# A change to a kernel

A Trainium2 kernel in raw Bass. Each change is traced through the code before it is run; then its result is given, and at the end why.

## The inputs

From the reference program:

~~~python
D_MODEL = 2048
BATCH = 1
SEQ = 256
DEPTH = 1
GLA_HEADS = 4
GLA_DK = 256
GLA_DV = 512
GLA_GATE_RANK = 16
GLA_GATE_TEMP = 16.0
GLA_CHUNK = 64
DSA_HEADS = 16
DSA_HEAD_DIM = 128
IDX_HEADS = 16
IDX_DIM = 64
DSA_TOPK = 256
DSA_QBLOCK = 128
MEM_LEN = 256
XATTN_HEADS = 4
XATTN_HEAD_DIM = D_MODEL // XATTN_HEADS
PEER_HEADS = 8
PEER_NKEYS = 128
PEER_NEXPERTS = PEER_NKEYS * PEER_NKEYS
PEER_KEY_DIM = 256
PEER_HALF = PEER_KEY_DIM // 2
PEER_TOPK = 16
PEER_BLOCK = 64
ROPE_THETA = 10000.0
RMS_EPS = 1e-6
IN_WIDTHS = (
    GLA_HEADS * GLA_DK,
    GLA_HEADS * GLA_DK,
    GLA_HEADS * GLA_DV,
    GLA_HEADS * GLA_DV,
    GLA_GATE_RANK,
    DSA_HEADS * DSA_HEAD_DIM,
    DSA_HEAD_DIM,
    DSA_HEAD_DIM,
    IDX_HEADS * IDX_DIM,
    IDX_DIM,
    IDX_HEADS,
    D_MODEL,
    D_MODEL,
)
IN_DIM = sum(IN_WIDTHS)
kernel_name = "hybrid_gla_dsa_peer_block"
_drawn_inputs = setup_inputs
def setup_inputs(seed: int = 0) -> dict:
    key = jax.random.key(seed)
    ks = jax.random.split(key, 24)
    f32 = jnp.float32
    D = D_MODEL
    L = DEPTH
    def nrm(k, shape, scale):
        return jax.random.normal(k, shape, f32) * scale
    def gain(k, shape):
        return 1.0 + 0.02 * jax.random.normal(k, shape, f32)
    return {
        "x": nrm(ks[0], (BATCH, SEQ, D), 1.0),
        "mem": nrm(ks[1], (BATCH, MEM_LEN, D), 1.0),
        "positions": jnp.broadcast_to(jnp.arange(SEQ, dtype=jnp.int32), (BATCH, SEQ)),
        "norm_mix_g": gain(ks[2], (L, D)),
        "w_in": nrm(ks[3], (L, D, IN_DIM), D ** -0.5),
        "gla_gate_w2": nrm(ks[4], (L, GLA_GATE_RANK, GLA_HEADS * GLA_DK), GLA_GATE_RANK ** -0.5),
        "gla_gate_b": nrm(ks[5], (L, GLA_HEADS * GLA_DK), 0.1),
        "gla_head_norm_g": gain(ks[6], (L, GLA_HEADS, GLA_DV)),
        "w_proj_gla": nrm(ks[7], (L, GLA_HEADS * GLA_DV, D), (GLA_HEADS * GLA_DV) ** -0.5),
        "w_proj_dsa": nrm(ks[8], (L, DSA_HEADS * DSA_HEAD_DIM, D), (DSA_HEADS * DSA_HEAD_DIM) ** -0.5),
        "w_out": nrm(ks[9], (L, D, D), D ** -0.5),
        "norm_x_g": gain(ks[10], (L, D)),
        "norm_mem_g": gain(ks[11], (L, D)),
        "w_xq": nrm(ks[12], (L, D, XATTN_HEADS * XATTN_HEAD_DIM), D ** -0.5),
        "w_xk": nrm(ks[13], (L, D, XATTN_HEADS * XATTN_HEAD_DIM), D ** -0.5),
        "w_xv": nrm(ks[14], (L, D, XATTN_HEADS * XATTN_HEAD_DIM), D ** -0.5),
        "w_xo": nrm(ks[15], (L, XATTN_HEADS * XATTN_HEAD_DIM, D), (XATTN_HEADS * XATTN_HEAD_DIM) ** -0.5),
        "norm_ffn_g": gain(ks[16], (L, D)),
        "peer_wq": nrm(ks[17], (L, D, PEER_HEADS * PEER_KEY_DIM), D ** -0.5),
        "peer_sub_keys": nrm(ks[18], (L, PEER_HEADS, 2, PEER_NKEYS, PEER_HALF), PEER_HALF ** -0.5),
        "peer_u": nrm(ks[19], (L, PEER_NEXPERTS, D), D ** -0.5),
        "peer_v": nrm(ks[20], (L, PEER_NEXPERTS, D), 0.5),
        "norm_final_g": gain(ks[21], (D,)),
    }
def setup_inputs(seed=0):
    import zlib
    import numpy as np
    out = dict(_drawn_inputs(seed))
    spreads = {}
    factors = {'gla_head_norm_g': 2.787,
     'norm_x_g': 4.819,
     'norm_mem_g': 3.886,
     'norm_final_g': 7.622,
     'norm_ffn_g': 5.867}
    for name, (base, spread) in spreads.items():
        noise = np.random.default_rng([zlib.crc32(name.encode()), seed]).standard_normal(out[name].shape)
        drawn = base * np.exp(spread * noise) if base else spread * noise
        out[name] = jnp.asarray(drawn.astype(out[name].dtype))
    for name, factor in factors.items():
        out[name] = (out[name] * factor).astype(out[name].dtype)
    return out
~~~

## The kernel

This version passes the check below. Parts that the changes do not touch are left out, as marked.

~~~python
from contextlib import ExitStack, contextmanager
import numpy as np
import concourse.bass as bass
from concourse import mybir
F32 = mybir.dt.float32
F32R = mybir.dt.float32r
I32 = mybir.dt.int32
U32 = mybir.dt.uint32
ALU = mybir.AluOpType
ACT = mybir.ActivationFunctionType
AX = mybir.AxisListType
P = 128
T = 256
TT = T // P
D = 2048
KT = D // P
CH = 256
UQ = 4
UK = KT // UQ
EPS = 1e-6
GLA_H, DK, DV, RANK = 4, 256, 512, 16
GATE_TEMP = 16.0
DSA_H, DH, IDX_H, IDX_D = 16, 128, 16, 64
TOPK = min(256, T // 4)
XH, XD = 4, D // 4
PEER_H, NKEYS, PTOP = 8, 128, 16
GROUPS = TT * PEER_H
# ... lines 28 to 33 stand in the diff
for _name, _w in (("g_q", GLA_H * DK), ("g_k", GLA_H * DK), ("g_v", GLA_H * DV), ("g_r", GLA_H * DV), ("g_low", RANK),
                  ("d_q", DSA_H * DH), ("d_k", DH), ("d_v", DH), ("i_q", IDX_H * IDX_D), ("i_k", IDX_D), ("i_w", IDX_H),
                  ("gate_a", D), ("gate_b", D)):
    COL[_name] = _at
    _at += _w
IN_DIM = _at
IQ = 0
DQ = IQ + 2
GB = DQ + 4
GL = GB + 8
GA = GL + 12
XK = GA + 8
WO = XK + 4
XV = WO + 4
XQ = XV + 4
XO = XQ + 4
PQ = XO + 4
END = PQ + 4
LEVELS = (64, 32, 16, 8, 4, 2, 1)
C_IDENT = 0
C_MASK = P
C_COLS = C_MASK + P * len(LEVELS)
C_IOTA = C_COLS + 8
C_END = C_IOTA + NKEYS
INV_D, SGN_D, INV_I, SGN_I, EPSC = range(C_COLS, C_COLS + 5)
G_MIX, G_X, G_MEM, G_FFN, G_HEAD, G_BIAS, G_ROWS = 0, 16, 32, 48, 64, 80, 88
TWO_PI_1 = 6.28125
TWO_PI_2 = 0.00193500518798828125
TWO_PI_3 = 2 * np.pi - TWO_PI_1 - TWO_PI_2
ROUND = 1.5 * 2.0 ** 23
PI = 3.1415925
HIDDEN = -1.0e38
TAKEN = -3.0e38
NEG = -1.0e30
def constants():
    c = np.zeros((P, C_END), np.float32)
    c[:, C_IDENT:C_IDENT + P] = np.eye(P, dtype=np.float32)
    j, i = np.arange(P)[:, None], np.arange(P)[None, :]
    for n, m in enumerate(LEVELS):
        c[:, C_MASK + n * P:C_MASK + (n + 1) * P] = (j // (2 * m) == i // (2 * m)) & (j % (2 * m) < m) & (i % (2 * m) >= m)
# ... lines 74 to 79 left out
    c[:, C_IOTA:] = np.arange(NKEYS, dtype=np.float32)
    return c
class Chain:
    def __init__(self, eng, sem, apart):
        self.eng, self.sem, self.apart, self.base, self.n = eng, sem, apart, 0, 0
    def __call__(self, ins):
        ins.then_inc(self.sem, 1)
        self.n += 1
        self.apart(self.sem, self.base + self.n)
# ... lines 89 to 109 left out
def hybrid_block(nc, a):
    ctx = ExitStack()
    sems = {}
    def sem(name):
        if name not in sems:
            sems[name] = ctx.enter_context(nc.semaphore(name))
        return sems[name]
    base = (nc.sbuf_base + 63) // 64 * 64
    K = 1024
    def sb(name, shape, at, dt=F32):
        return nc.alloc_sbuf_tensor_at("b_" + name, [P] + list(shape), dt, offset=base + int(at))[:]
    RAW, HI, LO, ACTV, ATTN, HT, SCR, MRG, WRK, SML = (0, 32 * K, 48 * K, 64 * K, 96 * K, 128 * K, 144 * K, 160 * K,
# ... lines 122 to 177 left out
    sims = sb("sims", [GROUPS, 2, NKEYS], SCR)
    R = MRG + 4 * K
    sc = sb("sc", [2, NKEYS], R)
    sc2 = sb("sc2", [2, NKEYS], R + K)
    cand = sb("cand", [PTOP, PTOP], R + 2 * K)
    cand2 = sb("cand2", [PTOP, PTOP], R + 3 * K)
    u_ring = sb("u_ring", [RING, D], ACTV)
    spread = sb("spread", [T, NKEYS], RAW)
    row_hot = sb("row_hot", [RING, NKEYS], MRG)
    col_hot = sb("col_hot", [SPREAD, NKEYS], MRG + 8 * K)
    e_hi = sb("e_hi", [2, BATCH, T], MRG, F32R)
    e_lo = sb("e_lo", [2, BATCH, T], MRG + 8 * K, F32R)
    v_raw = sb("v_raw", [4, VCOLS], HT)
    v_hi = sb("v_hi", [2, VCOLS], SCR, F32R)
    v_lo = sb("v_lo", [2, VCOLS], SCR + 8 * K, F32R)
    gfin = sb("gfin", [D], HT)
    consts = sb("consts", [C_END], SML)
    s1 = SML + 4 * ((C_END + 7) // 8 * 8)
    ones = sb("ones", [T], s1)
    gains = sb("gains", [G_ROWS], s1 + K)
    g_low = sb("g_low", [T], s1 + K + 384)
    rstd = sb("rstd", [T], s1 + 2 * K + 384)
    masked = sb("masked", [TT, P], s1 + 3 * K + 384)
    sg = sb("sg", [2, 2, T], s1 + 4 * K + 384)
    gain_rows = sb("gain_rows", [P], s1 + 4 * K + 384)
    w2 = sb("w2", [GLA_H * DK], WRK + 11.5 * K)
    isel_all = sb("isel_all", [2, GROUPS * PTOP], s1 + 4 * K + 384)
    w_all = sb("w_all", [GROUPS * PTOP], s1 + 6 * K + 384)
    turned = sb("turned", [3, T], SML + 4 * C_MASK)
    onehot = sb("onehot", [PTOP, PTOP], s1)
    idx_all = sb("idx_all", [GROUPS * PTOP], s1 + K + 384, U32)
    gates_all = sb("gates_all", [GROUPS * PTOP], s1 + 2 * K + 384)
    s0 = s1 + 3 * K + 384
    tv = sb("tv", [2, PTOP], s0)
    ti = sb("ti", [2, PTOP], s0 + 128, U32)
    tif = sb("tif", [2, PTOP], s0 + 256)
    cv = sb("cv", [PTOP], s0 + 384)
    ci = sb("ci", [PTOP], s0 + 448, U32)
    cpart = sb("cpart", [2, PTOP], s0 + 512, U32)
    cpartf = sb("cpartf", [2, PTOP], s0 + 640)
    s2 = s1 + 8 * K + 384
    negmax = sb("negmax", [8], s2)
    psums = sb("psums", [8], s2 + 32)
    prec = sb("prec", [8], s2 + 64)
    gsum = sb("gsum", [8], s2 + 96)
    stat = sb("stat", [8], s2 + 128)
# ... lines 224 to 229 stand in the diff
    def const(n):
        return consts[:, n:n + 1]
    def mask(n):
        return consts[:, C_MASK + n * P:C_MASK + (n + 1) * P]
    bank = [nc.alloc_psum_tensor(f"bank{n}", [P, 512], F32)[:] for n in range(8)]
    proj = [bank[c].rearrange("p (n t) -> p n t", n=2) for c in range(2)]
    w_landed = [sem(f"w_landed{s}") for s in range(2 * UQ)]
    w_high = sem("w_high")
    w_split = sem("w_split")
    units_used = sem("units_used")
    bank_free = [sem(f"bank_free{c}") for c in range(2)]
    def unit(p, c, q=0):
        return 8 * p + 4 * c + q
    def halves(x, m):
        return x.rearrange("p a (n s m) -> p (a n) s m", s=2, m=m)
    def load_pair(sp, apart, p, sources):
        for c, (w, col) in enumerate(sources):
            rows = w.rearrange("(q k p) n -> q p k n", q=UQ, p=P)
            for q in range(UQ):
                apart(w_split, unit(p, c, q) - 2 * UQ + 1)
                sp.dma_start(raw[:, UQ * c + q], rows[q][:, :, bass.ds(col, CH)]).then_inc(w_landed[UQ * c + q], 16)
    def split_high(act, p, c):
        for q in range(UQ):
            act.wait_ge(w_landed[UQ * c + q], p * 16 + 16)
            wait(act, units_used, unit(p, c, q) - UQ + 1)
            act.activation(w_hi[:, q], raw[:, UQ * c + q], ACT.Copy).then_inc(w_high, 1)
    def split_low(dve, p, c):
        for q in range(UQ):
            dve.wait_ge(w_high, unit(p, c, q) + 1)
            dve.tensor_tensor(w_lo[:, q], raw[:, UQ * c + q], w_hi[:, q].bitcast(F32), ALU.subtract).then_inc(w_split, 1)
    def multiply(pe, p, c, hi, lo, tokens_out=False):
        wait(pe, bank_free[c], p)
        for q in range(UQ):
            pe.wait_ge(w_split, unit(p, c, q) + 1)
            for n in range(2):
                for k in range(UK):
                    kt = UK * q + k
                    for t, (x, w) in enumerate(((hi, w_hi), (lo, w_hi), (hi, w_lo))):
                        if tokens_out:
# ... lines 269 to 296 left out
    def squared(eng, tag, q):
# ... lines 298 to 300 left out
        elif q % 2:
# ... lines 302 to 342 left out
    TURNED = ("x", "mem")
    def turn_in(pe, tag, src, steps=range(8)):
        before = nth(TURNED, tag, 8)
        for j in steps:
            wait(pe, sem("copied_in"), before + j - 3 if j > 3 else 0)
# ... lines 348 to 352 left out
    def copy_in(act, tag, dst, steps=range(8)):
        before = nth(TURNED, tag, 8)
        for j in steps:
            act.wait_ge(sem("turned_in"), before + j + 1)
# ... lines 357 to 374 left out
    def _(sp):
        apart = Apart(sp, w_split)
        sp.dma_start(xN, a["x"][0].rearrange("(t p) d -> p t d", p=P)).then_inc(sem("x_landed"), 16)
        sp.wait_ge(sem("x_landed"), 16)
        for i in range(2):
            load_pair(sp, apart, IQ + i, [(w_in, COL["i_q"] + (2 * i + c) * CH) for c in range(2)])
        def stream(first, lo, hi, w, col=0):
            with sp.Fori(lo, hi) as i:
                load_pair(sp, apart, first + i, [(w, i * 2 * CH + col + c * CH) for c in range(2)])
        def gated(first, gate, w):
            with sp.Fori(0, 4) as i:
                load_pair(sp, apart, i * 2 + first, [(w_in, i * 2 * CH + COL[gate] + c * CH) for c in range(2)])
                load_pair(sp, apart, i * 2 + first + 1, [(w, i * 2 * CH + c * CH) for c in range(2)])
        stream(DQ, 0, 4, w_in, COL["d_q"])
        gated(GB, "gate_b", square("w_proj_dsa"))
        with sp.Fori(0, GLA_H) as h:
            load_pair(sp, apart, h * 3 + GL, [(w_in, h * DK + COL[n]) for n in ("g_q", "g_k")])
            load_pair(sp, apart, h * 3 + GL + 1, [(w_in, h * DV + COL["g_v"] + c * CH) for c in range(2)])
            load_pair(sp, apart, h * 3 + GL + 2, [(w_in, h * DV + COL["g_r"] + c * CH) for c in range(2)])
        gated(GA, "gate_a", square("w_proj_gla"))
        for first, name in ((XK, "w_xk"), (WO, "w_out"), (XV, "w_xv"), (XQ, "w_xq"), (XO, "w_xo"), (PQ, "peer_wq")):
            stream(first, 0, 4, square(name))
        sp.wait_ge(sem("dotted"), GROUPS * PTOP)
        v_rows = a["peer_v"][0]
        def load_values(b, first=False):
            for n in range(4 * BATCH):
                if not (first and n < 4):
                    apart(sem("v_split"), b * 4 * BATCH + (n - 3))
                rows = v_rows[bass.ds(b * 2 * BATCH * P + n // 2 * P, P)]
                sp.dma_start(v_raw[:, n % 4], rows[:, n % 2 * VCOLS:(n % 2 + 1) * VCOLS]).then_inc(v_landed[n % 4], 16)
        load_values(0, first=True)
        with sp.Fori(1, NKEYS // (2 * BATCH)) as b:
            load_values(b)
        sp.wait_ge(sem("v_split"), 2 * NKEYS - 2)
        sp.dma_start(gfin, a["norm_final_g"].partition_broadcast(P)).then_inc(sem("final_gain_landed"), 16)
        for t in range(TT):
            for n in range(4):
                sp.wait_ge(sem("out_ready"), 4 * t + n + 1)
                sp.dma_start(a["out"][0, t * P:(t + 1) * P, n * 512:(n + 1) * 512], hN[:, t, n * 512:(n + 1) * 512]
                             ).then_inc(sem("out_stored"), 16)
        sp.wait_ge(sem("out_stored"), 16 * TT * 4)
    @block.gpsimd
    def _(pool):
        apart = Apart(pool, sem("keep_ready"))
        def drop_hidden(out, in_, fill, done):
            pool.affine_select(out=out[:, 0:P], in_=in_[:, 0:P], compare_op=ALU.is_ge, fill=fill, base=0,
                               pattern=[[-1, P]], channel_multiplier=1)
            pool.affine_select(out=out[:, P:3 * P], in_=in_[:, P:3 * P], compare_op=ALU.is_ge, fill=fill, base=P,
                               pattern=[[-1, T]], channel_multiplier=1).then_inc(done, 1)
        pool.wait_ge(sem("idx_added"), IDX_H)
        drop_hidden(sel_work, score, HIDDEN, sem("hidden_dropped"))
        pool.wait_ge(sem("selected"), 1)
        drop_hidden(keep, score, 0.0, sem("keep_ready"))
        pool.wait_ge(sem("gla_operand"), GLA_H)
        pool.dma_start(memN, a["mem"][0].rearrange("(t p) d -> p t d", p=P)).then_inc(sem("mem_landed"), 16)
        pool.wait_ge(sem("cross_out"), XH)
        pool.dma_start(skN, a["peer_sub_keys"][0].rearrange("h s n d -> n (h s) d")).then_inc(sem("keys_landed"), 16)
        normed(pool, "h3")
        pool.wait_ge(sem("h_rows"), 8)
        for t in range(TT):
            pool.dma_start(xnN[:, t], a["norm_ffn_g"][0].partition_broadcast(P)).then_inc(sem("ffn_gain_landed"), 16)
        u_rows = a["peer_u"][0]
        def gather_rows(g, slot, early=False):
            pool.wait_ge(sem("routed"), g + 1)
            if not early:
                apart(sem("dotted"), g * PTOP + (1 - RING))
            pool.tensor_copy(stage_idx[:, slot], idx_all[:, bass.ds(g * PTOP, PTOP)]).then_inc(sem("idx_staged"), 1)
            apart(sem("idx_staged"), g + 1)
            for k in range(PTOP):
                if early and k == 0:
                    pool.wait_ge(units_used, unit(PQ, 0))
                if early and k == RING // 2:
                    pool.wait_ge(units_used, unit(END, 0))
                if not early or k >= RING:
                    apart(sem("dotted"), g * PTOP + (k - RING + 1))
# ... lines 450 to 463 stand in the diff
        with pool.Fori(1, 4) as i:
# ... lines 465 to 480 stand in the diff
        for dst, src in ((gain_rows[G_MIX:G_X], a["norm_mix_g"][0].rearrange("(k p) -> k p", p=P)),
                         (gain_rows[G_X:G_MEM], a["norm_x_g"][0].rearrange("(k p) -> k p", p=P)),
                         (gain_rows[G_MEM:G_FFN], a["norm_mem_g"][0].rearrange("(k p) -> k p", p=P)),
                         (gain_rows[G_FFN:G_HEAD], a["norm_ffn_g"][0].rearrange("(k p) -> k p", p=P)),
                         (gain_rows[G_HEAD:G_BIAS], a["gla_head_norm_g"][0].rearrange("h (k p) -> (h k) p", p=P)),
                         (gain_rows[G_BIAS:G_ROWS], a["gla_gate_b"][0].rearrange("(k p) -> k p", p=P)),
                         (pos_i, a["positions"][0].partition_broadcast(P))):
            act.dma_start(dst, src).then_inc(sem("gains_landed"), 16)
        act.wait_ge(sem("x_landed"), 16)
        for dst, name, w in ((0, "i_k", IDX_D), (IDX_D, "i_k", IDX_D), (P, "d_k", DH), (2 * P, "d_v", DH), (3 * P, "i_w", IDX_H),
                             (3 * P + IDX_H, "g_low", RANK)):
            act.dma_start(small_w[:, :, dst:dst + w],
                          w_in[:, COL[name]:COL[name] + w].rearrange("(k p) n -> p k n", p=P)).then_inc(sem("small_landed"), 16)
        copy_in(act, "x", hT)
        act.wait_ge(sem("copied_in"), 8)
        squares(act, "x", hT, (0, 2))
        act.wait_ge(sem("gains_turned"), 1)
        act.activation(gains, bank[7][:, 0:G_ROWS], ACT.Copy).then_inc(sem("gains_ready"), 1)
        norm_root(act, "x")
        split_high(act, 0, 0)
        operand_high(act, "x", scr, act_hi)
        for n, tab in enumerate((sin_d, cos_d, sin_i, cos_i)):
            act.wait_ge(sem("angles"), n + 1)
            act.activation(tab, tab, ACT.Sin).then_inc(sem("tables"), 1)
        def swap_halves(src, w, done):
            for s in range(0, P, w):
                o = s ^ w
                ins = act.activation(swap[s:s + w, 0:src.shape[1]], src[o:o + w], ACT.Copy)
            ins.then_inc(done, 1)
        act.wait_ge(sem("small_done"), 5)
        operand_ready(act, "x")
        swap_halves(bank[2][:, 0:T].unsqueeze(1), IDX_D // 2, sem("small_swapped"))
        act.wait_ge(sem("small_roped"), 1)
        swap_halves(bank[3][:, 0:T].unsqueeze(1), DH // 2, sem("small_swapped"))
        act.activation(vdN, bank[4][:, 0:TT * DH].rearrange("p (t d) -> p t d", t=TT), ACT.Copy)
        act.activation(idx_w, bank[5][:, 0:TT * IDX_H].rearrange("p (t h) -> p t h", t=TT), ACT.Copy, scale=IDX_H ** -0.5)
        act.activation(g_low[0:RANK], bank[7][0:RANK, 0:T], ACT.Copy).then_inc(sem("small_copied"), 1)
        def index_relu(s):
            for h in range(4 * s, 4 * s + 4):
# ... lines 520 to 537 left out
        def dsa_high(j):
            for hh in range(2):
                act.wait_ge(sem("dsa_out"), j * 2 + hh + 1)
                act.activation(att_hi[:, bass.ds(j * 2 + hh, 1)], bank[6 + hh][:, 0:T].unsqueeze(1), ACT.Copy
# ... lines 542 to 567 left out
        def gate_step(first, gate_evac=sigmoid_gate):
            def step(i):
                evacuating(act, split_high, i * 2 + first, gate_evac)
                evacuating(act, split_high, i * 2 + first + 1, nothing)
# ... lines 572 to 585 left out
        def gla_head(h):
# ... lines 587 to 622 left out
            act.activation(att_hi[:, bass.ds(h * 4, 4)], onorm, ACT.Copy).then_inc(sem("gla_high"), 1)
# ... lines 624 to 650 left out
        def run(first, lo, hi, evac):
            over(act, lo, hi, lambda i: evacuating(act, split_high, i + first, evac))
        def keys_at(i, c):
            return kcT[:, bass.ds(i * 4 + 2 * c, 2)]
        def values_at(i, c):
            return vcN[:, :, bass.ds(i * 2 * CH + c * CH, CH)]
# ... lines 657 to 683 left out
        for h in range(XH):
            def evac(p, c, h=h):
# ... lines 686 to 693 left out
                elif h >= 1:
# ... lines 695 to 721 left out
        def peer_pair(p, i, last=False):
# ... lines 723 to 727 left out
            for c in range(2):
                act.wait_ge(sem("peer_scored"), i * 2 + c + 1)
                view = bank[2 + c].rearrange("p (s t n) -> p s t n", s=2, t=TT)
                for t in range(TT):
                    dst = sims[:, bass.ds(i * 2 + (t * PEER_H + c), 1)].rearrange("p g s n -> p (g s) n")
# ... lines 733 to 738 left out
        def spread_out(c):
            for m in range(SPREAD // 4):
                act.wait_ge(sem("token_spread"), c * SPREAD + 4 * m + 4)
                act.activation(spread[:, bass.ds(c * SPREAD + 4 * m, 4)], bank[m % 2].rearrange("p (t i) -> p t i", t=4),
                               ACT.Copy).then_inc(sem("spread_copied"), 1)
        def turned_tables(t):
            act.wait_ge(sem("tables_in_bank"), t + 1)
            act.activation(turned[:, :, t * P:(t + 1) * P], bank[0][:, 0:3 * P].rearrange("p (n t) -> p n t", n=3), ACT.Copy
# ... lines 747 to 751 left out
        def split_weights_high(b, slot):
            act.activation(e_hi[:, slot], spread[:, :, bass.ds(b * BATCH, BATCH)].rearrange("p t i -> p i t"), ACT.Copy
                           ).then_inc(sem("e_high"), 1)
        def values_high(b, first=False, last=False):
            for n in range(4 * BATCH):
                act.wait_ge(v_landed[n % 4], b * 64 + (n // 4 + 1) * 16)
                if not (first and n < 2):
                    act.wait_ge(sem("v_used"), b * 4 * BATCH + (n - 1))
                act.activation(v_hi[:, n % 2], v_raw[:, n % 4], ACT.Copy).then_inc(sem("v_high"), 1)
                if n % (2 * BATCH) == 3 and not (last and n > 4):
                    par = n // (2 * BATCH)
                    if not (first and par == 0):
# ... lines 764 to 792 left out
        values_high(0, first=True)
        with act.Fori(1, NKEYS // (2 * BATCH) - 1) as b:
            values_high(b)
        values_high(NKEYS // (2 * BATCH) - 1, last=True)
        for n in (0, 1, 4, 5, 2, 3, 6):
            act.wait_ge(sem("v_used"), 2 * NKEYS - 1 + n % 4 // 2)
# ... lines 799 to 803 left out
    def _(pe):
# ... lines 805 to 888 left out
        def gated(first, lo, hi):
            def step(i):
                for c in range(2):
                    multiply(pe, i * 2 + first, c, act_hi, act_lo)
                for c in range(2):
                    project(i * 2 + first + 1, c)
# ... lines 895 to 957 left out
        def run(first, lo, hi, hi_op, lo_op, tokens_out=False):
            def step(i):
                for c in range(2):
                    multiply(pe, i + first, c, hi_op, lo_op, tokens_out)
# ... lines 962 to 1007 left out
        run(XO, 0, 2, act_hi, act_lo)
        pe.wait_ge(sem("keys_landed"), 16)
        for g in range(2 * PEER_H):
            mm = pe.transpose(bank[2 + g // 4][:, (g % 4) * P:(g % 4 + 1) * P], skN[:, g], ident)
            if g % 4 == 3:
                mm.then_inc(sem("keys_turned"), 1)
        run(XO, 2, 4, act_hi, act_lo)
        pe.wait_ge(bank_free[1], PQ)
        pe.wait_ge(sem("keys_ready"), 4)
        def turn_rows(steps):
            for j in steps:
                if j >= 4:
                    pe.wait_ge(sem("h_rows"), j - 3)
                t = j // 4
                for k in range(4):
                    mm = pe.transpose(bank[2 + j % 4][:, k * P:(k + 1) * P], hT[:, (j % 4) * 4 + k, t * P:(t + 1) * P], ident)
                mm.then_inc(sem("rows_turned"), 1)
        turn_rows(range(4))
        norm_sums(pe, "h3")
        turn_rows(range(4, 8))
        operand_ready(pe, "h3")
        def peer_pair(i):
            for c in range(2):
                multiply(pe, i + PQ, c, att_hi, att_lo)
            for c in range(2):
                pe.wait_ge(bank_free[c], i + PQ + 1)
                wait(pe, sem("sims_ready"), i * 2 + c - 1)
                for s in range(2):
                    for t in range(TT):
                        o = (s * TT + t) * NKEYS
                        mm = pe.matmul(bank[2 + c][:, o:o + NKEYS], qp[:, c, s, t * P:(t + 1) * P],
                                       skT[:, bass.ds(i * 4 + 2 * c + s, 1)].rearrange("p g n -> p (g n)"), start=True, stop=True)
                mm.then_inc(sem("peer_scored"), 1)
        peer_pair(0)
        with pe.Fori(1, 4) as i:
            peer_pair(i)
        def turn_tables(t):
            pe.wait_ge(sem("weights_ready"), (t + 1) * PEER_H)
            wait(pe, sem("spread_copied"), t * P // 4)
            for n, src in enumerate((isel_all[:, 0], isel_all[:, 1], w_all)):
# ... lines 1048 to 1058 stand in the diff
        def seed(banks):
            for n in banks:
                pe.matmul(bank[n], ident, hN[:, n // 4, n % 4 * 512:(n % 4 + 1) * 512], start=True, stop=False,
                          skip_group_check=True)
        def values(b, last=False):
            for n in range(4 * BATCH):
                if n % (2 * BATCH) == 0:
                    pe.wait_ge(sem("e_split"), b * 2 + (n // (2 * BATCH) + 1))
                pe.wait_ge(sem("v_split"), b * 4 * BATCH + n + 1)
                slot, i, v = n // (2 * BATCH), n // 2 % BATCH, n % 2
                for t in range(TT):
                    for e, x in ((e_hi, v_hi), (e_lo, v_hi), (e_hi, v_lo)):
                        for m in range(2):
                            mm = pe.matmul(bank[4 * t + 2 * v + m], e[:, slot, i, t * P:(t + 1) * P],
                                           x[:, v, m * 512:(m + 1) * 512], start=False,
                                           stop=(last and n >= 4 * BATCH - 2 and x is v_lo), skip_group_check=True)
                mm.then_inc(sem("v_used"), 1)
        pe.wait_ge(sem("sims_ready"), PEER_H)
        seed(range(2, 8))
        turn_tables(0)
        spread_weights(0, first=True)
        with pe.Fori(1, 8) as c:
# ... lines 1081 to 1087 stand in the diff
            values(b)
        values(NKEYS // (2 * BATCH) - 1, last=True)
    @block.vector
    def _(dve):
        link = Chain(dve, sem("vector_step"), Apart(dve, sem("ones_ready")))
        dve.memset(ones, 1.0).then_inc(sem("ones_ready"), 1)
        dve.wait_ge(sem("copied_in"), 8)
        squares(dve, "x", hT, (1, 3), on_activation=False)
        dve.wait_ge(sem("gains_ready"), 1)
        norm_scale(dve, link, "x", hT, G_MIX)
        operand_low(dve, "x", scr, act_hi, act_lo)
        split_low(dve, 0, 0)
        dve.wait_ge(sem("gains_landed"), 16 * 7)
        link(dve.tensor_copy(pos_f, pos_i))
        for inv, sin_t, cos_t in ((INV_D, sin_d, cos_d), (INV_I, sin_i, cos_i)):
            link(dve.tensor_scalar(angle, pos_f, const(inv), None, ALU.mult))
            for tab, shift in ((sin_t, 0.0), (cos_t, 0.25)):
                link(dve.tensor_scalar(turns, angle, 1.0 / (2 * np.pi), shift, ALU.mult, ALU.add))
                link(dve.tensor_scalar(turns, turns, ROUND, None, ALU.add))
                link(dve.tensor_scalar(turns, turns, ROUND, None, ALU.subtract))
                link(dve.scalar_tensor_tensor(out=tab, in0=turns, scalar=-TWO_PI_1, in1=angle, op0=ALU.mult, op1=ALU.add))
                link(dve.scalar_tensor_tensor(out=tab, in0=turns, scalar=-TWO_PI_2, in1=tab, op0=ALU.mult, op1=ALU.add))
                link(dve.scalar_tensor_tensor(out=tab, in0=turns, scalar=-TWO_PI_3, in1=tab, op0=ALU.mult, op1=ALU.add))
                link(dve.tensor_scalar(tab, tab, shift * 2 * np.pi, PI, ALU.add, ALU.min))
                dve.tensor_scalar(tab, tab, -PI, None, ALU.max).then_inc(sem("angles"), 1)
        dve.wait_ge(sem("tables"), 4)
        for tab, sgn in ((sin_d, SGN_D), (sin_i, SGN_I)):
            link(dve.tensor_scalar(tab, tab, const(sgn), None, ALU.mult))
        def rope(src, n, cos_t, sin_t, out, done, bank_done=None):
            wide = [P, n, T]
            ins = dve.tensor_tensor(rot[:, 0:n], src, cos_t.unsqueeze(1).broadcast_to(wide), ALU.mult)
            if bank_done is not None:
                ins.then_inc(bank_done, 1)
            link(dve.tensor_tensor(swap[:, 0:n], swap[:, 0:n], sin_t.unsqueeze(1).broadcast_to(wide), ALU.mult))
            dve.tensor_tensor(out, rot[:, 0:n], swap[:, 0:n], ALU.add).then_inc(done, 1)
        dve.wait_ge(sem("small_swapped"), 1)
        rope(bank[2][:, 0:T].unsqueeze(1), 1, cos_i, sin_i, kiT.unsqueeze(1), sem("small_roped"))
        dve.wait_ge(sem("small_swapped"), 2)
        rope(bank[3][:, 0:T].unsqueeze(1), 1, cos_d, sin_d, kdT.unsqueeze(1), sem("small_roped"))
        def index_add(s):
# ... lines 1128 to 1170 left out
        def dsa_low(j):
            for hh in range(2):
                dve.wait_ge(sem("dsa_high"), j * 2 + hh + 1)
                o = bass.ds(j * 2 + hh, 1)
                dve.tensor_tensor(att_lo[:, o], bank[6 + hh][:, 0:T].unsqueeze(1), att_hi[:, o].bitcast(F32), ALU.subtract
# ... lines 1176 to 1195 left out
        def branch_b(i):
            def merge_b(p, c):
                multiplied(dve, p, c)
                dve.tensor_tensor(merged[:, bass.ds(i * 4 + 2 * c, 2)], proj[c], sg[:, c], ALU.mult).then_inc(bank_free[c], 1)
# ... lines 1200 to 1228 left out
        def gla_head(h):
            def level_diff(lev):
                m = P >> lev
                blocks = "p a (n m) -> p (a n) m"
                c = cum[:, bass.ds(h * 2, 2)].rearrange(blocks, m=2 * m)
                dve.tensor_tensor(decay[lev % 2].rearrange(blocks, m=2 * m), c, c[:, :, m - 1:m].broadcast_to([P, T // m, 2 * m]),
# ... lines 1235 to 1247 left out
            def levels_added(lo, hi):
                for lev in range(lo, hi):
# ... lines 1250 to 1254 left out
                    m = (mask(lev - 1) if lev < 8 else ident).unsqueeze(1).broadcast_to([P, 2, P])
# ... lines 1256 to 1281 left out
            for e in range(4):
                ins = dve.scalar_tensor_tensor(out=onorm[:, e], in0=bank[6 + e // 2][:, (e % 2) * T:(e % 2 + 1) * T],
                                               scalar=gains[:, bass.ds(h * 4 + G_HEAD + e, 1)], in1=rstd, op0=ALU.mult,
# ... lines 1285 to 1289 left out
            o = bass.ds(h * 4, 4)
# ... lines 1291 to 1294 left out
        def branch_a(i):
            def merge_a(p, c):
                multiplied(dve, p, c)
                link(dve.tensor_tensor(sg[:, c], proj[c], sg[:, c], ALU.mult))
                m = merged[:, bass.ds(i * 4 + 2 * c, 2)]
# ... lines 1300 to 1310 left out
        def run(first, lo, hi, evac=None):
            def step(i):
                def add_residual(p, c):
                    multiplied(dve, p, c)
                    r = hT[:, bass.ds(i * 4 + 2 * c, 2)]
                    dve.tensor_tensor(r, r, proj[c], ALU.add).then_inc(bank_free[c], 1)
                evacuating(dve, split_low, i + first, evac or add_residual)
# ... lines 1318 to 1367 left out
                                           op0=ALU.mult, op1=ALU.mult)
        link(ins)
        def top16(values, indices, src, rest):
            link(dve.max(values[:, 0:8], src))
            link(dve.max_index(indices[:, 0:8], values[:, 0:8], src))
            link(dve.match_replace(rest, values[:, 0:8], src, TAKEN))
            link(dve.max(values[:, 8:16], rest))
            link(dve.max_index(indices[:, 8:16], values[:, 8:16], rest))
        wide = [P, PTOP, PTOP]
        def route(g):
            at = bass.ds(g * PTOP, PTOP)
            link(dve.tensor_copy(sc, sims[:, bass.ds(g, 1)].rearrange("p g s n -> p (g s) n")))
            for s in range(2):
                top16(tv[:, s], ti[:, s], sc[:, s], sc2[:, s])
            link(dve.tensor_copy(tif, ti))
            link(dve.tensor_tensor(cand, tv[:, 0].unsqueeze(2).broadcast_to(wide), tv[:, 1].unsqueeze(1).broadcast_to(wide),
                                   ALU.add))
            wait(dve, sem("gate_exped"), g)
            top16(cv, ci, cand.rearrange("p a b -> p (a b)"), cand2.rearrange("p a b -> p (a b)"))
            dve.tensor_scalar(stat[:, 4:5], cv[:, 0:1], -1.0, None, ALU.mult).then_inc(sem("cands_ready"), 1)
            link(dve.tensor_scalar(cpart[:, 0], ci, 4, None, ALU.logical_shift_right))
            link(dve.tensor_scalar(cpart[:, 1], ci, PTOP - 1, None, ALU.bitwise_and))
            link(dve.tensor_copy(cpartf, cpart))
            for s in range(2):
                iota = consts[:, C_IOTA:C_IOTA + PTOP].unsqueeze(1).broadcast_to(wide)
                link(dve.tensor_tensor(onehot, cpartf[:, s].unsqueeze(2).broadcast_to(wide), iota, ALU.is_equal))
                link(dve.tensor_tensor(onehot, onehot, tif[:, s].unsqueeze(1).broadcast_to(wide), ALU.mult))
                link(dve.tensor_reduce(isel_all[:, s, at], onehot, AX.X, ALU.add))
            dve.scalar_tensor_tensor(out=idx_all[:, at], in0=isel_all[:, 0, at], scalar=float(NKEYS), in1=isel_all[:, 1, at],
                                     op0=ALU.mult, op1=ALU.add).then_inc(sem("routed"), 1)
            dve.wait_ge(sem("gate_exped"), g + 1)
            link(dve.reciprocal(stat[:, 5:6], stat[:, 5:6]))
            link(dve.tensor_scalar(gates_all[:, at], egate, stat[:, 5:6], None, ALU.mult))
        def dot_rows(g, t):
            for k in range(PTOP):
                dve.wait_ge(u_landed[k % RING], g * 32 + (k // RING + 1) * 16)
                u = u_ring[:, k % RING]
                dve.tensor_tensor_reduce(u, u, xnN[:, t], 1.0, 0.0, ALU.mult, ALU.add, dots[:, k:k + 1]
                                         ).then_inc(sem("dotted"), 1)
        def weigh(g):
# ... lines 1408 to 1417 stand in the diff
                dve.tensor_scalar(row_hot[:, k % RING], consts[:, C_IOTA:], turned[:, 0, token], turned[:, 2, token],
                                  ALU.is_equal, ALU.mult).then_inc(sem("rows_ready"), 1)
        def split_weights_low(b, slot):
            dve.wait_ge(sem("e_high"), b + 1)
            dve.tensor_tensor(e_lo[:, slot], spread[:, :, bass.ds(b * BATCH, BATCH)].rearrange("p t i -> p i t"),
                              e_hi[:, slot].bitcast(F32), ALU.subtract).then_inc(sem("e_split"), 1)
        def values_low(b, last=False):
            for n in range(4 * BATCH):
                dve.wait_ge(sem("v_high"), b * 4 * BATCH + n + 1)
                dve.tensor_tensor(v_lo[:, n % 2], v_raw[:, n % 4], v_hi[:, n % 2].bitcast(F32), ALU.subtract
                                  ).then_inc(sem("v_split"), 1)
                if n % (2 * BATCH) == 3 and not (last and n > 4):
                    par = n // (2 * BATCH)
                    split_weights_low(b * 2 + (par + 1), 1 - par)
        run(PQ, 0, 2, nothing)
        dve.wait_ge(sem("sims_ready"), 1)
        route(0)
        run(PQ, 2, 3, nothing)
        dve.wait_ge(sem("sims_ready"), 2)
        route(1)
        evacuating(dve, split_low, PQ + 3, nothing, last=True)
        dve.wait_ge(sem("sims_ready"), PEER_H)
        dot_rows(0, 0)
        route(2)
        weigh(0)
        with link.loop(1, 8, ROUTE_PER) as g:
            dot_rows(g, 0)
            route(g + 2)
            weigh(g)
        dot_rows(8, 1)
        route(10)
        weigh(8)
        mark_rows(0)
        with link.loop(9, 14, ROUTE_PER) as g:
            dot_rows(g, 1)
            route(g + 2)
            weigh(g)
            mark_rows(g - 8)
        for g in (14, 15):
# ... lines 1457 to 1465 stand in the diff
        values_low(NKEYS // (2 * BATCH) - 1, last=True)
        dve.wait_ge(sem("v_used"), 2 * NKEYS)
        link(dve.tensor_copy(hN[:, 1, 3 * 512:], bank[7]))
        link(dve.tensor_tensor_reduce(hN[:, 1, 3 * 512:], hN[:, 1, 3 * 512:], hN[:, 1, 3 * 512:], 1.0, 0.0, ALU.mult, ALU.add,
                                      gsum[:, 7:8]))
        dve.wait_ge(sem("out_squares"), 1)
        dve.tensor_reduce(stat[:, 6:8], gsum.rearrange("p (t n) -> p t n", t=TT), AX.X, ALU.add).then_inc(sem("out_summed"), 1)
        dve.wait_ge(sem("out_root"), 1)
        link(dve.reciprocal(stat[:, 0:2], stat[:, 6:8]))
        dve.wait_ge(sem("final_gain_landed"), 16)
        for t in range(TT):
            for n in range(4):
                c = slice(n * 512, (n + 1) * 512)
                dve.scalar_tensor_tensor(out=hN[:, t, c], in0=bank[4 * t + n], scalar=stat[:, t:t + 1], in1=gfin[:, c],
                                         op0=ALU.mult, op1=ALU.mult).then_inc(sem("out_ready"), 1)
    ctx.close()
DSA_PER = 14
GLA_PER = 8
ROUTE_PER = 29
_INS = ['x', 'mem', 'positions', 'norm_mix_g', 'w_in', 'gla_gate_w2', 'gla_gate_b', 'gla_head_norm_g', 'w_proj_gla',
        'w_proj_dsa', 'w_out', 'norm_x_g', 'norm_mem_g', 'w_xq', 'w_xk', 'w_xv', 'w_xo', 'norm_ffn_g', 'peer_wq',
        'peer_sub_keys', 'peer_u', 'peer_v', 'norm_final_g']
def kernel(**inputs):
    import concourse.bacc as bacc
    from concourse.bass_utils import run_bass_kernel_spmd
    nc = bacc.Bacc("TRN2", target_bir_lowering=False, num_devices=1)
    arrays = {f"in_{n}": np.ascontiguousarray(inputs[n]) for n in _INS}
    arrays["in_consts"] = constants()
    args = {n[3:]: nc.dram_tensor(n, v.shape, mybir.dt.from_np(v.dtype), kind="ExternalInput").ap() for n, v in arrays.items()}
    args["out"] = nc.dram_tensor("out_0", (1, T, D), F32, kind="ExternalOutput").ap()
    hybrid_block(nc, args)
    r = run_bass_kernel_spmd(nc, [arrays], core_ids=[0])
    return r.results[0]["out_0"]
~~~

## The check

Each version is built for the chip and then run in the instruction-level simulator with its race detector on. The run must end, and the outputs must be finite and agree with the reference within bounds. A version can fail by a data race, a semaphore race, a deadlock, NaN or inf, wrong values, a read of memory that it has not written, or a refusal by the build. The simulator fills memory that was never written with NaN and refuses most reads of bytes that still belong to an earlier tile.

## Change 1, to the kernel above

~~~diff
--- before.py
+++ after.py
@@ -28,6 +28,7 @@
 RING = 8
 BATCH = 4
 VCOLS = D // 2
+PLACES = 8
 SPREAD = 16
 COL = {}
 _at = 0
@@ -224,6 +225,7 @@
     egate = sb("egate", [PTOP], s2 + 160)
     dots = sb("dots", [PTOP], s2 + 224)
     gelu = sb("gelu", [PTOP], s2 + 288)
+    stage_place = sb("stage_place", [SPREAD], s2 + 352)
     stage_idx = sb("stage_idx", [4, PTOP], s2 + 416, U32)
     assert base + s2 + 672 <= nc.sbuf_usable_end
     ident = consts[:, C_IDENT:C_IDENT + P]
@@ -450,14 +452,17 @@
                 pool.indirect_dma_start(u_ring[:, k % RING], None, u_rows,
                                         bass.IndirectOffsetOnAxis(ap=stage_idx[:, slot, k:k + 1], axis=0)
                                         ).then_inc(u_landed[k % RING], 16)
-        def mark_places(c):
+        def mark_places(c, before, count=SPREAD):
             if isinstance(c, int) and c % PEER_H == 0:
                 pool.wait_ge(sem("tables_turned"), c // PEER_H + 1)
-            for k in range(SPREAD):
+            apart(sem("places_marked"), before)
+            pool.tensor_copy(stage_place, turned[:, 1, bass.ds(c * SPREAD, SPREAD)]).then_inc(sem("place_staged"), 1)
+            apart(sem("place_staged"), c + 1)
+            for k in range(count):
                 if not isinstance(c, int) or c > 0:
-                    pool.wait_ge(sem("token_spread"), c * SPREAD + (k + 1 - SPREAD))
-                pool.tensor_scalar(col_hot[:, k], consts[:, C_IOTA:], turned[:, 1, bass.ds(c * SPREAD + k, 1)], None,
-                                   ALU.is_equal).then_inc(sem("places_ready"), 1)
+                    apart(sem("token_spread"), c * SPREAD + (k + 1 - SPREAD))
+                pool.tensor_scalar(col_hot[:, k], consts[:, C_IOTA:], stage_place[:, k:k + 1], None, ALU.is_equal
+                                   ).then_inc(sem("places_marked"), 1)
         gather_rows(0, 0, early=True)
         pool.wait_ge(sem("sims_ready"), PEER_H)
         gather_rows(1, 1)
@@ -465,16 +470,16 @@
             for s in range(2):
                 gather_rows(i * 2 + s, s)
         gather_rows(8, 0)
-        mark_places(0)
+        mark_places(0, 0)
         with pool.Fori(0, 3) as i:
             for s in range(2):
                 gather_rows(i * 2 + (9 + s), 1 - s)
-                mark_places(i * 2 + (1 + s))
+                mark_places(i * 2 + (1 + s), (i * 2 + (1 + s)) * SPREAD)
         gather_rows(15, 1)
-        mark_places(7)
-        mark_places(8)
+        mark_places(7, 7 * SPREAD)
+        mark_places(8, 8 * SPREAD, PLACES)
         with pool.Fori(9, GROUPS) as c:
-            mark_places(c)
+            mark_places(c, c * PLACES + 8 * (SPREAD - PLACES), PLACES)
     @block.scalar
     def _(act):
         act.dma_start(consts, a["consts"]).then_inc(sem("consts_landed"), 16)
@@ -1048,11 +1053,16 @@
                 mm = pe.transpose(bank[0][:, n * P:(n + 1) * P], src[:, t * P:(t + 1) * P], ident)
             mm.then_inc(sem("tables_in_bank"), 1)
             pe.wait_ge(sem("tables_turned"), t + 1)
-        def spread_weights(c, first=False):
+        def spread_weights(c, first=False, shared=False):
             for k in range(SPREAD):
                 if k % 4 == 0 and not (first and k < 8):
                     pe.wait_ge(sem("spread_copied"), c * (SPREAD // 4) + (k // 4 - 1))
-                pe.wait_ge(sem("places_ready"), c * SPREAD + k + 1)
+                if not shared:
+                    pe.wait_ge(sem("places_marked"), c * SPREAD + k + 1)
+                elif k < PLACES:
+                    pe.wait_ge(sem("places_marked"), c * PLACES + (8 * (SPREAD - PLACES) + k + 1))
+                elif k % 4 == 0:
+                    pe.wait_ge(sem("more_places"), c * ((SPREAD - PLACES) // 4) + ((k - PLACES) // 4 + 1 - 2 * (SPREAD - PLACES)))
                 pe.wait_ge(sem("rows_ready"), c * SPREAD + k + 1)
                 pe.matmul(bank[k // 4 % 2][:, k % 4 * P:(k % 4 + 1) * P], col_hot[:, k], row_hot[:, k % RING], start=True,
                           stop=True).then_inc(sem("token_spread"), 1)
@@ -1081,7 +1091,7 @@
             spread_weights(c)
         turn_tables(1)
         with pe.Fori(8, GROUPS) as c:
-            spread_weights(c)
+            spread_weights(c, shared=True)
         pe.wait_ge(sem("spread_copied"), T // 4)
         seed(range(2))
         with pe.Fori(0, NKEYS // (2 * BATCH) - 1) as b:
@@ -1408,10 +1418,16 @@
             at = bass.ds(g * PTOP, PTOP)
             dve.wait_ge(sem("gelu_ready"), g + 1)
             dve.tensor_tensor(w_all[:, at], gelu, gates_all[:, at], ALU.mult).then_inc(sem("weights_ready"), 1)
-        def mark_rows(c):
+        def mark_rows(c, shared=False):
             if isinstance(c, int) and c % PEER_H == 0:
                 dve.wait_ge(sem("tables_turned"), c // PEER_H + 1)
             for k in range(SPREAD):
+                if shared and k == PLACES:
+                    dve.wait_ge(sem("token_spread"), c * SPREAD)
+                    for j in range(PLACES, SPREAD, 4):
+                        dve.tensor_tensor(col_hot[:, j:j + 4], consts[:, C_IOTA:].unsqueeze(1).broadcast_to([P, 4, NKEYS]),
+                                          turned[:, 1, bass.ds(c * SPREAD + j, 4)].unsqueeze(2).broadcast_to([P, 4, NKEYS]),
+                                          ALU.is_equal).then_inc(sem("more_places"), 1)
                 if not isinstance(c, int) or c > 0 or k >= RING:
                     dve.wait_ge(sem("token_spread"), c * SPREAD + (k + 1 - RING))
                 token = bass.ds(c * SPREAD + k, 1)
@@ -1457,9 +1473,9 @@
             dot_rows(g, 1)
             weigh(g)
             mark_rows(g - 8)
-        mark_rows(8)
+        mark_rows(8, shared=True)
         with dve.Fori(9, GROUPS) as c:
-            mark_rows(c)
+            mark_rows(c, shared=True)
         split_weights_low(0, 0)
         with dve.Fori(0, NKEYS // (2 * BATCH) - 1) as b:
             values_low(b)
~~~

### Trace

1. The hunks in order.
- Adds `PLACES = 8`.
- Adds `stage_place` [128, 16] fp32 at `s2 + 352`.
- Pool `mark_places`: copies 16 columns of `turned[:, 1]` into `stage_place`; new semaphores `place_staged` and `places_marked` (the latter replaces `places_ready`); the `token_spread` waits move to `apart`.
- Pool calls pass `before`; groups 8 to 15 write only `col_hot[:, 0:8]`.
- PE `spread_weights`: groups 8 to 15 wait on `places_marked` for k<8 and on `more_places` at k=8 and k=12.
- DVE `mark_rows`: for groups 8 to 15 it writes `col_hot[:, 8:12]` and `[:, 12:16]` and increments `more_places`.
- The DVE calls for c=8 to 15 pass `shared=True`.

2. Does `stage_place` overlap a neighbour? `gelu` covers s2+288 to s2+352. `stage_place` takes 16×4 = 64 bytes, s2+352 to s2+416, where `stage_idx` starts. The assert on s2+672 still bounds it. Its only writer is the new `tensor_copy`, and its readers follow `apart(sem("place_staged"), c + 1)`, which needs that copy's own increment. The class `Apart` is in the left-out lines; its uses read as a wait for at least the given value.

3. The `places_marked` count. Groups 0 to 7 add 16 each, giving 128 after group 7. Group 8 has `before` = 128 and adds 8, giving 136. Group 9 has `before` = 72+64 = 136. Group 15 has 120+64 = 184 = 128+7×8, and the final total is 192. For i=0, s=0, `before` is 16; for i=2, s=1 it is 96, group 6. Each `before` equals the full count issued so far, so every reader of `stage_place` has completed before the next copy overwrites it. The Trainium skill, GPSIMD Engine Reference, warns that consecutive Pool instructions are no barrier; here both directions carry a semaphore wait.

4. PE waits on `places_marked`. Unshared: c×16+k+1, from 1 to 128. Shared: c=8 gives 64+64+k+1 = 129 to 136; c=9 gives 137 to 144; c=15 gives 185 to 192. These match the Pool increments one for one.

5. The `more_places` count. DVE adds 2 per shared group (j=8, j=12). PE waits c×2 + (k−8)//4 + 1 − 16: c=8 gives 1 and 2, c=9 gives 3 and 4, c=15 gives 15 and 16. Both increments come from the one DVE queue. Matmuls k=9 to 11 and 13 to 15 stand behind the waits at k=8 and k=12 in the PE stream.

6. Can DVE overwrite `col_hot[:, 8:16]` while the previous group's matmuls read it? The new line waits `token_spread` ≥ c×16, which for c=8 is 128, every matmul of group 7. For c=8 the previous writers were Pool's group 7 instructions k=8 to 15; the matmuls of group 7 waited on `places_marked` up to 128, so the chain through PE orders Pool's writes before DVE's. For c≥9 the previous writer is DVE itself, ordered through `more_places` and `token_spread`. Pool's writes of slots 0 to 7 wait `token_spread` ≥ 16c+k−15, the completion of matmul k of group c−1 (c=9, k=0: 129, matmul 0 of group 8). Pool and DVE slots are disjoint in the shared groups.

7. Reads of `turned[:, 1]`. DVE's new read for c=8 covers tokens 136 to 143, behind `dve.wait_ge(sem("tables_turned"), 2)` at the top of `mark_rows(8)`; later groups follow on that queue, the last reading tokens 252 to 255 of 256. Pool's copy at c=8 reads tokens 128 to 143 after its own wait for 2; c=1 to 7 read tokens 16 to 127 after the wait for 1 at c=0. `turned_tables(1)` writes tokens 128 to 255 only, apart from those. The increment of `tables_turned` is in left-out lines.

8. Is there a cycle of waits? DVE in group 8 waits at k=0 for `token_spread` ≥ 121 and at k=7 for ≥ 128. At k=8 the new wait for 128 is already met, both `more_places` increments are issued, and only then comes the wait for 129. PE's matmul 0 of group 8 needs `places_marked` 129 and `rows_ready` 129. Pool reaches that after `before` = 128, its copy, and `token_spread` ≥ 113. None of these needs group 8's matmuls. PE at k=8 needs `more_places`, which does not depend on the current group. Pool in group 9 needs `places_marked` 136 (its own) and `token_spread` 129 to 136, matmuls 0 to 7 of group 8. No wait points back on itself.

9. Does the Pool wait on a semaphore that can be met ambiguously? `place_staged` has one increment per group, and Pool waits for c+1 before any further copy is issued. `places_marked` has up to 16 Pool increments outstanding, as `places_ready` had, while PE waits on intermediate values. The same page says each core takes the instructions in turn and an instruction completes when all eight cores are done, so the k-th increment follows the k-th instruction's writes. In groups 1 to 7 the `token_spread` values are 16c+k−15 ≥ 1; group 0 skips them.

10. Operand legality. The new DVE `tensor_tensor` has two SBUF fp32 inputs, both starting at partition 0, so the warning in the Trainium skill, VectorE: DVE Perf Modes, about inputs in different quadrants does not apply. Shapes are [128, 4, 128] on all three operands. In the `Fori` the second input has a register offset with a zero-step last dimension; `level_diff` has that combination, `cum[:, bass.ds(h * 2, 2)]` broadcast, and the pattern keeps partitions in dimension 0. Pool touches SBUF only; its pointer scalar `stage_place[:, k:k + 1]` is now static, and its copy has the form of the `stage_idx` copy. The neighbouring DVE instructions write `row_hot` at MRG to MRG+4K, away from `col_hot` at MRG+8K.

11. Values. `is_equal(iota[n], turned[p, 1, 16c+j+i])` written to `col_hot[p, j+i, n]` is the same one-hot that Pool produced for slot k = j+i and token 16c+k.

12. Later reuse: `e_lo` aliases `col_hot` at MRG+8K. Its first writer `split_weights_low(0, 0)` waits on `e_high`, produced from `spread`, which requires the finished matmuls; ACT's wait for that is in left-out lines and untouched. The new DVE writes precede matmuls k=8 to 15 of group 15. The change adds a net two semaphores and several register expressions in the Pool, PE and DVE loops; the totals cannot be formed from the printed lines.

13. All counts agree on the first, middle and last groups, and no cycle or unordered access appears. The riskiest new access is DVE's write of `col_hot[:, 8:16]` in group 8 over slots that Pool wrote and PE read in group 7; `dve.wait_ge(sem("token_spread"), c * SPREAD)` closes it. The remaining risk lies in the builder's register or semaphore limits and in the unseen `Apart`. The version is expected to pass.

Verdict before the run: it passes the check (chance of passing: 82 in 100).

### Result

The version passed the check.

## Why change 1 passed

A near version failed with a data race:

~~~text
RaceCondition: Single-core race (core 0)
WRITE(b_stage_place_154) without proper synchronization with prior op READ(b_stage_place_154) which is Pool instruction #424, but this WRITE is only synchronized with Pool instructions through #423.
[cut]
~~~

From that version to this one (the hunks that bear on the fault; 5 others are left out):

~~~diff
--- before.py
+++ after.py
@@ -452,14 +453,15 @@
                                         bass.IndirectOffsetOnAxis(ap=stage_idx[:, slot, k:k + 1], axis=0)
                                         ).then_inc(u_landed[k % RING], 16)
-        def mark_places(c):
+        def mark_places(c, before, count=SPREAD):
             if isinstance(c, int) and c % PEER_H == 0:
                 pool.wait_ge(sem("tables_turned"), c // PEER_H + 1)
+            apart(sem("places_marked"), before)
             pool.tensor_copy(stage_place, turned[:, 1, bass.ds(c * SPREAD, SPREAD)]).then_inc(sem("place_staged"), 1)
             apart(sem("place_staged"), c + 1)
-            for k in range(SPREAD):
+            for k in range(count):
                 if not isinstance(c, int) or c > 0:
                     apart(sem("token_spread"), c * SPREAD + (k + 1 - SPREAD))
                 pool.tensor_scalar(col_hot[:, k], consts[:, C_IOTA:], stage_place[:, k:k + 1], None, ALU.is_equal
-                                   ).then_inc(sem("places_ready"), 1)
+                                   ).then_inc(sem("places_marked"), 1)
         gather_rows(0, 0, early=True)
         pool.wait_ge(sem("sims_ready"), PEER_H)
@@ -469,14 +471,14 @@
                 gather_rows(i * 2 + s, s)
         gather_rows(8, 0)
-        mark_places(0)
+        mark_places(0, 0)
         with pool.Fori(0, 3) as i:
             for s in range(2):
                 gather_rows(i * 2 + (9 + s), 1 - s)
-                mark_places(i * 2 + (1 + s))
+                mark_places(i * 2 + (1 + s), (i * 2 + (1 + s)) * SPREAD)
         gather_rows(15, 1)
-        mark_places(7)
-        mark_places(8)
+        mark_places(7, 7 * SPREAD)
+        mark_places(8, 8 * SPREAD, PLACES)
         with pool.Fori(9, GROUPS) as c:
-            mark_places(c)
+            mark_places(c, c * PLACES + 8 * (SPREAD - PLACES), PLACES)
     @block.scalar
     def _(act):
~~~

The weakest place is `stage_place`: one 16-column buffer, rewritten by Pool's `tensor_copy` for every group and read as pointer scalar by that group's `tensor_scalar` instructions. The rule comes from the message: a Pool write over bytes that an earlier Pool instruction reads needs a wait or an explicit drain covering that reader; queue order is not accepted.

In the near version the copy of groups 9 to 15 has no wait that covers the previous group's readers. The `token_spread` waits inside group c reach only 16c, the matmuls of group c−1. The message reports a write of `b_stage_place_154` ordered through Pool instruction #423 while #424 reads it. The write is the `tensor_copy`; #424 is an earlier `tensor_scalar`, since those instructions are the only readers of `stage_place`; the message names neither the group nor k.

The line that closes it is `apart(sem("places_marked"), before)`. Every reader increments `places_marked`, and `before` equals all increments issued so far: 16c for groups 0 to 8 (0, 16, …, 112, 128), then `c * PLACES + 8 * (SPREAD - PLACES)`, which gives 136 at c=9 and 184 at c=15, since those groups issue 8 readers each.

The Trainium skill, GPSIMD Engine Reference, warns that consecutive Pool instructions are no barrier, but its measured case is a read of partitions that another core wrote. Whether the near version's overwrite harms a chip is not run.

The trace in hindsight. Step 3 decided it: it recounted `before` (16, 96, 128, 136, 184) against the `places_marked` increments, the wait whose absence the near version's message exposes. Step 13 ranked DVE's write of `col_hot[:, 8:16]` as riskiest; the one failure shown lies instead in the reuse of `stage_place`, which step 3 had closed. Steps 2, 7 and 12 rested on left-out lines (`Apart`, the increment of `tables_turned`, ACT's wait before `e_high`), and step 10 leaned on `level_diff` for the register-offset broadcast operand. The pass settles, for the build and simulator only, the doubts about register and semaphore limits, that operand, and `Apart` serving as the needed wait.

To carry over. When a change adds a single staging buffer that Pool rewrites on each loop trip and then reads, check that a wait or an explicit drain before the rewrite covers the previous trip's last reader. Recount the wait value where the number of readers per trip changes.
